# A change to a kernel

A Trainium2 kernel in raw Bass. Each change is traced through the code before it is run; then its result is given, and at the end why.

## The inputs

From the reference program:

~~~python
D_MODEL = 1024
BATCH = 1
SEQ = 256
DEPTH = 1
DEC_BATCH = 1
DEC_SEQ = 2048
PAST_LEN = 256
GRID_W = 64
CONV_DIM = 512
CONV_WIDTH = 31
N_HEADS = 8
QK_NOPE = 64
QK_ROPE = 32
V_DIM = 64
Q_LORA = 256
KV_LORA = 128
N_EXPERTS = 16
EXPERT_FF = 512
EC_FACTOR = 2
ROPE_BASE = 10000.0
Q_BLOCK = 128
EPS = 1e-6
IN_SIZES = (2 * CONV_DIM, Q_LORA, KV_LORA, QK_ROPE, 2 * D_MODEL)
IN_COLS = sum(IN_SIZES)
IN_SPLITS = tuple(int(s) for s in np.cumsum(IN_SIZES)[:-1])
kernel_name = 'hybrid_conformer_mla_ec_moe_diffusion_step'
~~~

The reference program's inputs, by name, type and shape:

~~~text
x_prompt: float32 [1, 256, 1024]
x_sample: float32 [1, 2048, 1024]
cache_ckv: float32 [1, 1, 256, 128]
cache_kpe: float32 [1, 1, 256, 32]
c: float32 [1, 1024]
c_ctx: float32 [1024]
w_ada: float32 [1, 1024, 6144]
b_ada: float32 [1, 6144]
norm1: float32 [1, 1024]
w_in: float32 [1, 1024, 3488]
conv_dw: float32 [1, 31, 512]
conv_dw_b: float32 [1, 512]
conv_ln_g: float32 [1, 512]
conv_ln_b: float32 [1, 512]
w_conv_out: float32 [1, 512, 1024]
q_norm: float32 [1, 256]
w_qb: float32 [1, 256, 768]
kv_norm: float32 [1, 128]
w_kvb: float32 [1, 128, 1024]
w_o_mla: float32 [1, 512, 1024]
w_out: float32 [1, 1024, 1024]
norm2: float32 [1, 1024]
w_router: float32 [1, 1024, 16]
w_e_gate: float32 [1, 16, 1024, 512]
w_e_up: float32 [1, 16, 1024, 512]
w_e_down: float32 [1, 16, 512, 1024]
final_norm: float32 [1024]
~~~

## The kernel

This version passes the check below. Parts that the changes do not touch are left out, as marked.

~~~python
# ... lines 1 to 3 stand in the diff
from concourse import mybir
F32 = mybir.dt.float32
F32R = mybir.dt.float32r
BF16 = mybir.dt.bfloat16
U32 = mybir.dt.uint32
ACT = mybir.ActivationFunctionType
ALU = mybir.AluOpType
AX = mybir.AxisListType
P = 128
D = 1024
KD = D // P
S = 2048
PR = 256
T = S + PR
PAST = 256
KEYS = PAST + T
BLK = 512
# ... lines 21 to 26 left out
H = 8
# ... lines 28 to 30 left out
E = 16
FF = 512
CAP = 2 * S // E
CAPP = 2 * PR // E
LIST = 64
EPS = 1e-6
W1 = 2
# ... lines 38 to 51 left out
class Scope:
    def __init__(self, nc, ctx, tag):
        self.nc, self.ctx, self.tag, self.numbers = nc, ctx, tag, []
        ctx.callback(self.zero_sems)
    def sb(self, name, shape, dt=F32):
        return self.ctx.enter_context(self.nc.sbuf_tensor(f"{self.tag}_{name}", shape, dt))
    def ps(self, name, shape):
        return self.ctx.enter_context(self.nc.psum_tensor(f"{self.tag}_{name}", shape, F32))
    def sem(self, name):
        sem = self.ctx.enter_context(self.nc.semaphore(f"{self.tag}_{name}"))
        self.numbers.append(sem.num)
        return sem
    def sems(self, name, n):
        return [self.sem(f"{name}{k}") for k in range(n)]
# ... lines 66 to 77 left out
def front_phase(nc, t, hT_hi, hT_lo, w_first, ident, silu, kept):
    AU = 16
    NBL = len(BLOCKS)
    PAIRS = T // P // 2
# ... lines 82 to 88 left out
    AT = {jb: n for n, jb in enumerate(OUT)}
# ... lines 90 to 92 left out
    PO = 3
    with ExitStack() as ctx:
        p = Scope(nc, ctx, "fr")
        raw = p.sb("raw", [P, KD, P])
        w_hi, w_lo = p.sb("w_hi", [P, 2, KD, P], F32R), p.sb("w_lo", [P, 2, KD, P], F32R)
# ... lines 98 to 113 left out
        po = p.ps("po", [P, PO, BLK])
# ... lines 115 to 483 left out
def latents_phase(nc, t, V, ident, raw, room, other, wc_hi, wc_lo):
    NBL = len(BLOCKS)
    RING, PO, SA, SD = 2, 5, 4, 2
# ... lines 487 to 492 left out
    AT = {o: n for n, o in enumerate(OUT)}
    TAKES, ROPES, STAGED, ROTATED = [], [], [], []
# ... lines 495 to 500 left out
    with ExitStack() as ctx:
# ... lines 502 to 520 left out
        po = p.ps("po", [P, PO, BLK])
# ... lines 522 to 532 left out
        with nc.Block() as block:
# ... lines 534 to 651 left out
            def _(pe):
# ... lines 653 to 670 left out
                def project(o):
# ... lines 672 to 690 left out
                    else:
                        at = {"n": 4 * (i // 2) + i % 2, "r": 4 * i + 2, "p": 4 * i + 3}[kind]
                        m = slice(at * P, (at + 1) * P)
                        for k in range(2):
                            x_hi, x_lo = qn_hi[:, k, tok:tok + size], qn_lo[:, k, tok:tok + size]
# ... lines 696 to 723 left out
            def _(pool):
# ... lines 725 to 732 left out
                def low(b):
# ... lines 734 to 748 left out
            def _(dve):
# ... lines 750 to 765 left out
                def low(b):
# ... lines 767 to 770 left out
                def rotate(b, i):
                    o = (b, "r", i)
                    tok, n = BLOCKS[b]
                    s, first, at = ROTATED.index(o), ROPES.index(o), AT[o]
# ... lines 775 to 807 left out
def attention_phase(nc, t, V, ident, raw, c_ld, room, other, wc_hi, wc_lo, wo_hi, wo_lo, banks, mixed, norm, eps,
# ... lines 809 to 813 left out
    BH = NB + 1
# ... lines 815 to 818 left out
    AT = {4 + 5 * r // 2: r for r in range(PIECES)}
# ... lines 820 to 857 left out
    with ExitStack() as ctx:
# ... lines 859 to 912 left out
        def max_unit(m, half):
            _, b, c = STEPS[m]
            first = 2 * (c % 2) + half if paired(m) else 2 * half
# ... lines 916 to 919 left out
        with nc.Block() as block:
# ... lines 921 to 1211 left out
            def _(dve):
# ... lines 1213 to 1257 left out
                def divide(j):
                    dve.wait_ge(sum_mm, j + 1)
                    first = BH * (H - 1)
# ... lines 1261 to 1330 left out
def mix_phase(nc, t, raw, c_ld, m_ld, wc_hi, wc_lo, wo_hi, wo_lo, w1_hi, w1_lo, banks, mixed, norm, eps,
              c_hi, c_lo, sq, inv, o, pm, inv_ld, o_st):
    M = D // P
    NBL = len(BLOCKS)
    RING, GRING = 6, 4
    with ExitStack() as ctx:
# ... lines 1337 to 1353 left out
        mm_done, gated, mix_done = (p.sem(n) for n in ("mm_done", "gated", "mix_done"))
# ... lines 1355 to 1370 left out
        with nc.Block() as block:
# ... lines 1372 to 1430 left out
            def _(pool):
                def low(b, x, hi, lo, high, made, done, used):
# ... lines 1433 to 1509 left out
            def _(dve):
# ... lines 1511 to 1533 left out
                def center(b):
                    n = BLOCKS[b][1]
                    dve.wait_ge(mean_mm, b)
                    for k in range(CT):
                        dve.tensor_tensor(c[:, b % 2, k, 0:n], c[:, b % 2, k, 0:n], mean[:, 0:n], ALU.subtract).then_inc(cent_done, 1)
# ... lines 1539 to 1550 left out
                for i in range(2 * M * NBL):
                    b, r, m = part_of(i)
                    late = 2 if b == 0 else 0
# ... lines 1554 to 1563 left out
            def _(pe):
# ... lines 1565 to 1577 left out
                for i in range(MADE, 2 * M * NBL):
                    b, r, m = part_of(i)
                    n = BLOCKS[b][1]
                    late = 2 if b == 0 else 0
# ... lines 1582 to 1589 left out
                    for k in range(CT):
# ... lines 1591 to 1593 left out
                            pe.wait_ge(c_lo_done, CT * (b - 1) + k + 1)
                        for q, (a, e) in enumerate(((0, 0), (1, 0), (0, 1))):
# ... lines 1596 to 1602 stand in the diff
    ROUNDS = 15
    with ExitStack() as ctx:
# ... lines 1605 to 1611 stand in the diff
        m_raw = [raw[:, (1 - i) * 2 * D:(2 - i) * 2 * D].rearrange("p (k n) -> p k n", k=KD) for i in range(2)]
        m_hi, m_lo = p.sb("m_hi", [P, 2, KD, 2 * P], F32R), p.sb("m_lo", [P, 2, KD, 2 * P], F32R)
# ... lines 1614 to 1621 left out
        ex, aff = p.sb("ex", [P, 2, E]), p.sb("aff", [P, 2, E])
        po = p.ps("po", [P, 2, D])
        tp = p.ps("tp", [P, D])
        lbank = p.ps("lbank", [P, BLK])
        quarters, lg = lbank[:, 0:2 * P], lbank[:, 2 * P:2 * P + 2 * E].rearrange("p (v e) -> p v e", v=2)
        at = p.ps("at", [E, 2, P])
        raw_at = [wraw[:, 0], wraw[:, 1], y[:, 0], y[:, 1], hT[:, 0].rearrange("p k n -> p (k n)"),
                  hT[:, 1].rearrange("p k n -> p (k n)")]
        w_ld, wr_ld = p.sems("w_ld", KD - W1), p.sem("wr_ld")
        rows_ld = p.sem("rows_ld")
        x_ld, x2_st, h_st = p.sems("x_ld", 2), p.sems("x2_st", 2), p.sems("h_st", 2)
        w_hi_done, w_lo_done = p.sem("w_hi_done"), p.sems("w_lo_done", 2)
# ... lines 1634 to 1636 left out
        gain_done, mm_done, gated, x2_done = (p.sem(n) for n in ("gain_done", "mm_done", "gated", "x2_done"))
# ... lines 1638 to 1648 left out
        cand, low = k.sb("cand", [P, 4], U32), k.sb("low", [P, 1])
        reach = k.sb("reach", [P, 4])
        bits = k.sb("bits", [P, ROUNDS, 4], U32)
        same, before, stride = k.sb("same", [P, P]), k.sb("before", [P, P]), k.sb("stride", [P, E])
# ... lines 1653 to 1661 left out
        over3 = x[:, 0, 0:3 * QUARTERS * LIST].rearrange("p (c n) -> p c n", c=3)
# ... lines 1663 to 1673 stand in the diff
            k.sem(n) for n in ("atp_done", "turned", "tab_done", "tail", "sums_done", "listed_done", "list_st"))
        def pipeline(eng, step, loop=True):
# ... lines 1676 to 1687 left out
        with nc.Block() as block:
            @block.sync
            def _(sp):
                def load_m(i, slot):
# ... lines 1692 to 1695 left out
                    sp.dma_start(m_raw[slot], t["mixed"][:, bass.ds(i * 2 * P, 2 * P)].rearrange("(k p) n -> p k n", p=P)
                                 ).then_inc(m_ld[slot], 16)
                def load_x(i, u):
                    sp.dma_start(x[:, u], t["x"][bass.ds((2 * i + u) * P, P), :]).then_inc(x_ld[u], 16)
                for k in range(KD - W1):
                    if k == 2:
                        load_m(1, 1)
                    sp.dma_start(raw_at[k], t["w_out"][(W1 + k) * P:(W1 + k + 1) * P, :]).then_inc(w_ld[k], 16)
# ... lines 1704 to 1718 left out
                sp.dma_start(slots, t["rank_slots"]).then_inc(slots_ld, 16)
# ... lines 1720 to 1726 left out
                def step(c, slot, prev, old):
# ... lines 1728 to 1737 left out
                    for u in range(2):
# ... lines 1739 to 1742 left out
                        sp.dma_start(t["x2"][bass.ds(j * P, P), :], y[:, u]).then_inc(x2_st[u], 16)
                        if i + 1 < PAIRS:
                            load_x(i + 1, u)
                    for u in range(2):
                        j = 2 * i + u
                        sp.wait_ge(h_done, j + 1)
                        sp.dma_start(t["h2"][bass.ds(j * P, P), :], h[:, u]).then_inc(h_st[u], 16)
                pipeline(sp, step, loop=False)
# ... lines 1751 to 1758 stand in the diff
                sp.wait_ge(list_st, 16 * QUARTERS)
                for u in range(2):
                    sp.wait_ge(x2_st[u], 16 * PAIRS)
                    sp.wait_ge(h_st[u], 16 * PAIRS)
            @block.scalar
            def _(act):
                def split_m(i, slot, half):
                    act.wait_ge(m_ld[slot], 16 * half + 16)
                    wait(act, mm_done, 2 * i - 2)
                    act.activation(m_hi[:, slot], m_raw[slot], ACT.Copy).then_inc(m_hi_done, 1)
                act.wait_ge(m_ld[0], 16)
                for ks in HALVES:
                    act.activation(m_hi[:, 0, ks], m_raw[0][:, ks], ACT.Copy).then_inc(first_hi, 1)
                for k in range(KD - W1):
                    act.wait_ge(w_ld[k], 16)
                    act.activation(w2_hi[:, k], raw_at[k], ACT.Copy).then_inc(w_hi_done, 1)
# ... lines 1775 to 1777 left out
                for dst, src in ((same_b, same[:]), (before_b, before[:]), (stride_b, stride[:])):
                    act.activation(dst, src, ACT.Copy).then_inc(same_done, 1)
                def copy_quarters(i):
                    act.wait_ge(quarters_done, i + 1)
                    act.activation(lps[:], quarters, ACT.Copy).then_inc(lps_done, 1)
                def copy_h(j, i, u):
                    act.wait_ge(tp_done, j + 1)
                    wait(act, quarters_done, i)
                    act.activation(hT[:, u], tp[:].rearrange("p (k n) -> p k n", k=KD), ACT.Copy).then_inc(hT_done, 1)
# ... lines 1787 to 1824 left out
                copy_aff(LAST - 1)
# ... lines 1826 to 1831 stand in the diff
                copy_aff(LAST)
                act.wait_ge(slots_ld, 16)
                act.activation(slots_b, slots, ACT.Copy).then_inc(same_done, 1)
                act.wait_ge(max_done, QUARTERS * LIST // 8)
                act.activation(listed[:, :, :, 1], val[:], ACT.Copy).then_inc(listed_done, 1)
            @block.gpsimd
            def _(pool):
                for k in range(0, KD - W1, 2):
                    pool.wait_ge(w_hi_done, k + 1)
                    pool.tensor_tensor(w2_lo[:, k], raw_at[k], w2_hi[:, k].bitcast(F32), ALU.subtract).then_inc(w_lo_done[0], 1)
# ... lines 1842 to 1857 left out
                pool.wait_ge(affT_done, LAST)
# ... lines 1859 to 1864 stand in the diff
                    dve.wait_ge(m_hi_done, i)
                    dve.tensor_tensor(m_lo[:, slot], m_raw[slot], m_hi[:, slot].bitcast(F32), ALU.subtract
                                      ).then_inc(m_lo_done, 1)
                for half, ks in enumerate(HALVES):
                    dve.wait_ge(first_hi, half + 1)
                    dve.tensor_tensor(m_lo[:, 0, ks], m_raw[0][:, ks], m_hi[:, 0, ks].bitcast(F32), ALU.subtract).then_inc(first_lo, 1)
                for k in range(1, KD - W1, 2):
                    dve.wait_ge(w_hi_done, k + 1)
                    dve.tensor_tensor(w2_lo[:, k], raw_at[k], w2_hi[:, k].bitcast(F32), ALU.subtract).then_inc(w_lo_done[1], 1)
# ... lines 1874 to 1879 left out
                def gated_sum(j, i, u, s):
                    dve.wait_ge(mm_done, j + 1)
                    wait(dve, x2_st[u], 16 * i)
                    dve.tensor_tensor(y[:, u], po[:, u], gate[:, s], ALU.mult).then_inc(gated, 1)
# ... lines 1884 to 1896 left out
                def largest(i):
                    dve.wait_ge(lg_done, i + 1)
                    dve.tensor_reduce(top[:], lg, AX.X, ALU.max, negate=True).then_inc(top_done, 1)
                def affinities(i):
                    dve.wait_ge(ex_done, 2 * i + 2)
                    wait(dve, aff_done, 2 * i)
                    dve.reciprocal(einv[:], esum[:]).then_inc(einv_done, 1)
                    dve.wait_ge(einv_done, i + 1)
                    wait(dve, at_done, i)
                    for v in range(2):
                        dve.tensor_scalar(aff[:, v], ex[:, v], einv[:, v:v + 1], None, ALU.mult).then_inc(aff_done, 1)
# ... lines 1908 to 1944 left out
                dve.memset(tab[:], 0.0).then_inc(tab_done, 1)
                dve.memset(count[:, 0:1], float(LIST)).then_inc(count_done, 1)
                dve.wait_ge(const_ld, 16 * 6)
                dve.tensor_copy(cand[:], bits[:, 0]).then_inc(cand_done, 1)
                sort_round(QUARTERS - 2, 0)
                largest(LAST - 2)
                for r in range(1, 3):
                    sort_round(QUARTERS - 2, r)
                affinities(LAST - 2)
                for r in range(3, 7):
                    sort_round(QUARTERS - 2, r)
                largest(LAST - 1)
                sort_round(QUARTERS - 2, 7)
                affinities(LAST - 1)
                gated_sum(2 * LAST, LAST, 0, 1)
                def prompt_round(r):
                    if r == 0:
                        dve.wait_ge(affT_done, PAIRS)
# ... lines 1963 to 1970 left out
                def token_numbers():
# ... lines 1972 to 1975 left out
                def tab_prompt():
                    dve.wait_ge(turned, 1)
                    dve.wait_ge(tab_done, 1)
                    dve.tensor_copy(tab[0:CAPP, :, 2, 0].bitcast(U32), tbank[0:CAPP, 0]).then_inc(tab_done, 1)
                    dve.tensor_copy(tab[:, :, 2, 1], tbank[:, 1]).then_inc(tab_done, 1)
                    dve.tensor_copy(tab[:, :, 3, 0].bitcast(U32), tbank[:, 2]).then_inc(tab_done, 1)
                beside = {r: [lambda n=n: sort_round(QUARTERS - 1, n) for n in ns]
                          for r, ns in {1: (1,), 2: (2, 3), 5: (4, 5), 6: (6,), 7: (7,)}.items()}
# ... lines 1984 to 1997 stand in the diff
                    for c in range(3):
                        dve.tensor_scalar(over3[:, c], aff4[:].rearrange("p q n -> p (q n)"),
                                          cand[:, c + 1:c + 2].bitcast(F32), None, ALU.is_ge, ALU.add, accum_out=count[:, c + 1:c + 2]
                                          ).then_inc(count_done, 1)
                    for work in beside.get(r, ()):
                        work()
                    dve.wait_ge(total_done, r + 1)
                    dve.scalar_tensor_tensor(out=reach[:], in0=total, scalar=float(CAP), in1=cand[:].bitcast(F32),
                                             op0=ALU.is_ge, op1=ALU.mult).then_inc(reach_done, 1)
                    dve.wait_ge(reach_done, r + 1)
# ... lines 2008 to 2014 stand in the diff
                        dve.wait_ge(tail, steps_done[0])
                    op(*args, **kw).then_inc(tail, 1)
                    steps_done[0] += 1
                dve.wait_ge(count_done, 3 * ROUNDS + 1)
                for n, compare in enumerate((ALU.is_gt, ALU.is_ge)):
                    dve.tensor_scalar(over3[:, n], aff4[:].rearrange("p q n -> p (q n)"), low[:], None, compare).then_inc(tail, 1)
# ... lines 2021 to 2040 left out
                dve.tensor_tensor(pos[:], place, base[:], ALU.add).then_inc(tail, 1)
            @block.tensor
            def _(pe):
                def dense(j, i, slot, u, between=()):
# ... lines 2045 to 2047 left out
                    for k in range(KD):
                        if isinstance(i, int) and i == 0 and u == 0 and k % 4 == 0:
                            pe.wait_ge(first_lo, k // 4 + 1)
                        if isinstance(i, int) and i == 0 and u == 0 and k >= W1:
                            pe.wait_ge(w_lo_done[(k - W1) % 2], (k - W1) // 2 + 1)
# ... lines 2053 to 2061 left out
                    mm.then_inc(mm_done, 1)
# ... lines 2063 to 2103 left out
                def turn_tables():
                    pe.wait_ge(hT_done, 2 * PAIRS)
# ... lines 2106 to 2108 left out
                    pe.transpose(tbank[:, 2], quarter[:].rearrange("e g n -> e (g n)"), ident[0:E, 0:E]).then_inc(turned, 1)
                def totals(r):
                    pe.wait_ge(count_done, 3 * r + 4)
                    wait(pe, reach_done, r)
# ... lines 2113 to 2129 left out
                for r in range(1, ROUNDS):
# ... lines 2131 to 2133 left out
                        turn(2 * LAST + 1, 1)
                    if r == 7:
# ... lines 2136 to 2142 stand in the diff
                turn_tables()
                pe.wait_ge(gated, 2 * PAIRS)
# ... lines 2145 to 2152 left out
                for q in range(QUARTERS):
                    pe.wait_ge(tail, 10 + q)
                    for i in range(2):
                        cols = slice(i * P, (i + 1) * P)
                        pe.matmul(place[:, i], past[:, q, cols], stride_b, start=(q == 0), stop=False, skip_group_check=True)
# ... lines 2158 to 2164 stand in the diff
    TOK = CAP + CAPP
    QD = D // 4
    M = FF // P
# ... lines 2168 to 2179 stand in the diff
        gate, gate3 = p.sb("gate", [P, D]), p.sb("gate3", [P, QD])
        idx_g, idx_s = p.sb("idx_g", [P, 2, 4], U32), p.sb("idx_s", [P, 2, 4], U32)
        val_s = p.sb("val_s", [P, 2, 4])
        bank = [p.ps("g", [P, BLK]), p.ps("u", [P, BLK])]
        py, y3 = p.ps("py", [P, 2, D]), p.ps("y3", [P, QD])
        turn_bank = [bank[0][:], bank[1][:]] + [py[:, i, n * BLK:(n + 1) * BLK] for i in range(2) for n in range(2)]
# ... lines 2186 to 2199 stand in the diff
        xq = p.sb("xq", [P, QD])
        sum_l, mean_l, root_l, rstd_l = (p.sb(n, [P, 3]) for n in ("sum_l", "mean_l", "root_l", "rstd_l"))
        norm_ld, fx_ld, f_st, row_ld, row_st = (
            p.sem("norm_ld"), p.sems("fx_ld", U), p.sems("f_st", U), p.sems("row_ld", 3), p.sems("row_st", 3))
# ... lines 2204 to 2207 left out
        tab_ld = p.sems("tab_ld", 5)
# ... lines 2209 to 2223 left out
        with nc.Block() as block:
            @block.sync
            def _(sp):
                def load_gates():
                    sp.dma_start(gate[:], t["mod"][0, 5 * D:6 * D].partition_broadcast(P)).then_inc(gate_ld, 16)
                    for g in range(4):
# ... lines 2230 to 2248 stand in the diff
                for g in range(4):
# ... lines 2250 to 2259 left out
            def _(pool):
                def gather(e, u):
                    pool.wait_ge(pick_done, e + 1)
                    pool.sem_inc(may_issue, 1)
                    for i, (_, n) in enumerate(SL):
                        pool.indirect_dma_start(xg[0:n, i], None, t["h2"], bass.IndirectOffsetOnAxis(ap=idx_g[0:n, u, i:i + 1], axis=0)
                                                ).then_inc(xg_ld[i], 16)
                def scatter(e, u):
# ... lines 2268 to 2270 left out
                    pool.sem_inc(may_issue, 1)
# ... lines 2272 to 2277 left out
                def split_gu(q, slot):
                    pool.wait_ge(ghi_done, q + 1)
                    pool.tensor_tensor(gu_lo[:, slot], raw_gu[:, slot], gu_hi[:, slot].bitcast(F32), ALU.subtract
                                       ).then_inc(glo_done, 1)
# ... lines 2282 to 2286 left out
                def gather_rows():
# ... lines 2288 to 2291 left out
                    pool.sem_inc(may_issue, 1)
                    for i in range(2):
                        pool.indirect_dma_start(xg[:, i], None, t["x2"], bass.IndirectOffsetOnAxis(ap=idx_s[:, 1, i:i + 1], axis=0)
                                                ).then_inc(row_ld[i], 16)
# ... lines 2296 to 2306 stand in the diff
                    for m in range(M):
# ... lines 2308 to 2310 left out
                        if not (last and m == M - 1) and not (first and m == 0):
                            split_gu(M * e + m + 1, (m + 1) % 2)
                        if m == 1 and not first:
# ... lines 2314 to 2326 left out
                pool.sem_inc(may_issue, 1)
# ... lines 2328 to 2336 left out
            def _(act):
                def split_gu(q, slot, half):
                    act.wait_ge(gu_ld[slot], 16 * half + 16)
                    wait(act, u_mm, q - 1)
                    act.activation(gu_hi[:, slot], raw_gu[:, slot], ACT.Copy).then_inc(ghi_done, 1)
                def x_hi_part(e, i, half, u):
                    n = SL[i][1]
                    act.wait_ge(tp_done, 6 * e + 2 * i + half + 1)
                    act.activation(x_hi[:, u, 4 * half:4 * half + 4, SL[i][0]:SL[i][0] + n],
                                   turned_in(e, i, half)[:, 0:4 * n].rearrange("p (k n) -> p k n", k=4), ACT.Copy).then_inc(xhi_done, 1)
                def squares(n):
# ... lines 2348 to 2350 left out
                    wait(act, rstd_done, n - U + 1)
# ... lines 2352 to 2359 stand in the diff
                def expert(e, u, first, last):
                    for m in range(M):
                        q, slot = M * e + m, m % 2
                        if not (last and m == M - 1) and not (first and m == 0):
                            split_gu(q + 1, (m + 1) % 2, 2 * e + (m + 1) // 2)
                        act.wait_ge(d_ld[m], 16 * e + 16)
                        if not (first and m < 2):
                            act.wait_ge(d_mm, q - 1)
                        act.activation(d_hi[:, slot], raw_d[:, m], ACT.Copy).then_inc(dhi_done, 1)
# ... lines 2369 to 2373 left out
                        act.activation(act_g[:], bank[0][:, 0:TOK], ACT.Silu).then_inc(silu_done, 1)
                        act.wait_ge(hid_done, q + 1)
                        act.activation(h_hi[:, slot], hid[:, slot, 0:CAP], ACT.Copy).then_inc(hhi_done, 1)
# ... lines 2377 to 2394 left out
            def _(dve):
                def pick(e, u):
                    wait_tab(dve, e)
                    for i in range(3):
                        wait(dve, xg_ld[i], 16 * (e - 1))
# ... lines 2400 to 2408 left out
                def x_lo_part(e, i, half, u):
# ... lines 2410 to 2412 left out
                    dve.tensor_tensor(x_lo[part], turned_in(e, i, half)[:, 0:4 * n].rearrange("p (k n) -> p k n", k=4),
                                      x_hi[part].bitcast(F32), ALU.subtract).then_inc(xlo_done, 1)
                def scale_y(e, u):
                    dve.wait_ge(d_mm, M * e + M)
# ... lines 2417 to 2424 left out
                def normed(n):
# ... lines 2426 to 2430 left out
                    dve.reciprocal(rstd[:, u:u + 1], root[:, u:u + 1]).then_inc(rstd_done, 1)
# ... lines 2432 to 2440 stand in the diff
                        x_lo_part(0, i, half, 0)
                def expert(e, u, first, last):
                    for m in range(M):
# ... lines 2444 to 2448 left out
                        dve.wait_ge(dhi_done, q + 1)
                        dve.tensor_tensor(d_lo[:, slot], raw_d[:, m], d_hi[:, slot].bitcast(F32), ALU.subtract
                                          ).then_inc(dlo_done, 1)
# ... lines 2452 to 2457 left out
                        if not (first and m < 2):
                            dve.wait_ge(hhi_done, q - 1)
                            dve.wait_ge(hlo_done, q - 1)
                            dve.wait_ge(d_mm, q - 1)
                        dve.tensor_tensor(hid[:, slot], bank[1][:, 0:TOK], act_g[:], ALU.mult).then_inc(hid_done, 1)
# ... lines 2463 to 2497 left out
            def _(pe):
# ... lines 2499 to 2504 left out
                def down(slot, first_piece, last_piece):
                    for i in range(2):
                        for h, w in ((h_hi, d_hi), (h_hi, d_lo), (h_lo, d_hi)):
                            for n in range(2):
                                pe.matmul(py[:, i, n * BLK:(n + 1) * BLK], h[:, slot, i * P:(i + 1) * P],
                                          w[:, slot, n * BLK:(n + 1) * BLK],
                                          start=(first_piece and h is h_hi and w is d_hi),
                                          stop=(last_piece and h is h_lo))
                def down_prompt(slot, piece):
                    for g in range(4):
                        mm = pe.matmul(y3[g * CAPP:(g + 1) * CAPP, :], hid[:, slot, CAP:TOK], raw_d[:, piece, g * QD:(g + 1) * QD],
                                       start=(piece == 0), stop=(piece == M - 1), skip_group_check=True)
                    mm.then_inc(d_mm, 1)
                def keep_busy(count):
# ... lines 2519 to 2533 stand in the diff
                            elif m > 1 and not last:
                                pe.wait_ge(xlo_done, 6 * e + 6 + 2 * (m - 1) - 1 + g)
                            wait(pe, (silu_done, hid_done)[g], q)
                            for k in range(KD):
                                for w, x in ((gu_hi, x_hi), (gu_lo, x_hi), (gu_hi, x_lo)):
                                    mm = pe.matmul(bank[g][:, 0:TOK], w[:, slot, g, k], x[:, u, k],
                                                   start=(k == 0 and w is gu_hi and x is x_hi),
                                                   stop=(k == KD - 1 and x is x_lo))
                            mm.then_inc((g_mm, u_mm)[g], 1)
                        if m > 0 and not last:
                            pe.wait_ge(xlo_done, 6)
                            pe.wait_ge(silu_done, q + 1)
                            pe.wait_ge(xg_ld[m - 1], 16 * e + 32)
                            turn(e + 1, m - 1, 0, 1 - u)
                        if not (first and m == 0):
                            pe.wait_ge(hlo_done, q)
                            pe.wait_ge(dlo_done, q)
# ... lines 2551 to 2561 left out
                pe.wait_ge(dlo_done, M * E)
# ... lines 2563 to 2568 left out
def program(nc, t, upto=99):
    with ExitStack() as ctx:
        ident = ctx.enter_context(nc.sbuf_tensor("identity", [P, P], F32))
        silu = ctx.enter_context(nc.sbuf_tensor("silu", [P, KD, 2], F32))
        tab = ctx.enter_context(nc.sbuf_tensor("tab", [P, E, 4, 2], F32))
        pos = ctx.enter_context(nc.sbuf_tensor("pos", [P, 2, E], U32))
        with ExitStack() as hold:
            hT_hi = hold.enter_context(nc.sbuf_tensor("hT_hi", [P, KD, T], F32R))
            with ExitStack() as early:
                w_first = early.enter_context(nc.sbuf_tensor("w_first", [P, 2 * KD, 2, BLK], F32))
            hT_lo = hold.enter_context(nc.sbuf_tensor("hT_lo", [P, KD, T], F32R))
# ... lines 2580 to 2589 stand in the diff
                wc_hi = split.enter_context(nc.sbuf_tensor("wc_hi", [P, CT, D], F32R))
                wc_lo = split.enter_context(nc.sbuf_tensor("wc_lo", [P, CT, D], F32R))
                wo_hi, wo_lo = (room[:, i * CT * D:(i + 1) * CT * D].rearrange("p (k d) -> p k d", d=D) for i in range(2))
                V = split.enter_context(nc.sbuf_tensor("V", [P, H, KEYS // P, DV], F32))
# ... lines 2594 to 2596 left out
                inv_ld, norm_ld = (split.enter_context(nc.semaphore(name)) for name in ("inv_ld", "norm_ld"))
                o_st = [split.enter_context(nc.semaphore(f"o_st{k}")) for k in range(2)]
# ... lines 2599 to 2602 left out
                eps = split.enter_context(nc.sbuf_tensor("eps", [P, 1], F32))
                q_lo1 = split.enter_context(nc.sbuf_tensor("q_lo1", [P, T], F32R))
                k_lo1 = split.enter_context(nc.sbuf_tensor("k_lo1", [P, KEYS], F32R))
                c_hi, c_lo = (x[:, 0:CT * BLK].rearrange("p (k n) -> p k n", n=BLK) for x in (q_lo1, k_lo1))
                banks = split.enter_context(nc.psum_tensor("banks", [P, 8, BLK], F32))
                attention_phase(nc, t, V, ident, raw, c_ld, room, other, wc_hi, wc_lo, wo_hi, wo_lo, banks, mixed, norm, eps,
                                q_lo1, k_lo1, c_hi, c_lo, sq, inv, inv_ld, norm_ld, o_st)
# ... lines 2610 to 2618 stand in the diff
    "sums": [H, T], "inverse": [H, T], "ranked": [S * E, 2], "mixed": [D, T], "x2": [T, D], "h2": [T, D],
}
def rotary_constants():
# ... lines 2622 to 2627 left out
    first = d % half < half // 2
# ... lines 2629 to 2643 left out
def laid_out(i):
# ... lines 2645 to 2663 left out
    w_gate_up = np.stack([i["w_e_gate"][0], i["w_e_up"][0]]).reshape(2, E, KD, P, FF // P, P)
    w_gate_up = w_gate_up.transpose(1, 4, 3, 0, 2, 5).reshape(E * FF // P, P, 2, KD, P)
# ... lines 2666 to 2711 left out
~~~

## The check

Each version is built for the chip and then run in the instruction-level simulator with its race detector on. The run must end, and the outputs must be finite and agree with the reference within bounds. A version can fail by a data race, a semaphore race, a deadlock, NaN or inf, wrong values, a read of memory that it has not written, or a refusal by the build. The simulator fills memory that was never written with NaN and refuses most reads of bytes that still belong to an earlier tile. The race detector takes semaphore waits and drains, with what follows from them, as order. Queue order serves between TensorE's matmuls and transposes, except in the row-tile case below; on another engine it does not order a compute instruction's write after an earlier compute instruction's read, whatever the distance. It also counts as data races, when nothing orders them, two engines on one PSUM bank and 32-partition quadrant, reads included; two matmuls from different row tiles of one tiling mode into one bank and quadrant; and two Pool instructions in which different Q7 cores both read or both write the same 16 partitions, the cores being counted from each operand's start partition. A wait on an engine's compute instruction covers its earlier compute instructions. Most reads of SBUF or PSUM bytes last written under another tensor's name are refused, padding included.

## Change 1, to the kernel above

~~~diff
--- before.py
+++ after.py
@@ -1,3 +1,4 @@
+import collections
 from contextlib import ExitStack
 import numpy as np
 import concourse.bass as bass
@@ -1596,7 +1597,12 @@
                             mm = pe.matmul(parts[:, i % RING, 0:n], w[a][:, k, cols], x[e][:, k, 0:n],
                                            start=(k == 0 and q == 0), stop=(k == CT - 1 and q == 2))
                     mm.then_inc(mm_done, 1)
-def out_phase(nc, t, tab, pos, ident, raw, m_ld, w1_hi, w1_lo, gu_ld):
+FirstExpert = collections.namedtuple("FirstExpert", "gu_ld d_ld ghi_done glo_done")
+def expert_buffers(raw, late):
+    gu_hi, gu_lo = (late[:, i * 4 * D:(i + 1) * 4 * D].rearrange("p (s g k n) -> p s g k n", s=2, g=2, k=KD) for i in range(2))
+    raw_d = raw[:, 0:4 * D].rearrange("p (m d) -> p m d", d=D)
+    return gu_hi, gu_lo, raw_d
+def out_phase(nc, t, tab, pos, ident, raw, m_ld, w1_hi, w1_lo, late, first):
     PAIRS = T // P // 2
     LAST = PAIRS - 1
     QUARTERS, LISTS = 4, P // E
@@ -1605,7 +1611,10 @@
         p = Scope(nc, ctx, "op")
         affT = p.sb("affT", [E, T])
         wraw = p.sb("wraw", [P, 2, D])
-        w2_hi, w2_lo = p.sb("w_hi", [P, KD - W1, D], F32R), p.sb("w_lo", [P, KD - W1, D], F32R)
+        w2_hi, w2_lo = (late[:, i * (KD - W1) * D:(i + 1) * (KD - W1) * D].rearrange("p (k d) -> p k d", d=D)
+                        for i in range(2))
+        gu_hi, gu_lo, raw_d = expert_buffers(raw, late)
+        raw_gu = raw[:, 0:4 * D].rearrange("p (s g k n) -> p s g k n", s=2, g=2, k=KD)
         w_hi = [w1_hi[:, k] for k in range(W1)] + [w2_hi[:, k] for k in range(KD - W1)]
         w_lo = [w1_lo[:, k] for k in range(W1)] + [w2_lo[:, k] for k in range(KD - W1)]
         gate, gain, shift = p.sb("gate", [P, 2, D]), p.sb("gain", [P, 2, D]), p.sb("shift", [P, 2, D])
@@ -1663,11 +1672,12 @@
         past = x[:, 1, 0:QUARTERS * CAP // 2].bitcast(BF16).rearrange("p (q n) -> p q n", q=QUARTERS)
         sums = po[:, 0, 0:E]
         total, ahead, off_sum = sums[:, 0:4], sums[:, 4:4 + QUARTERS], sums[:, 8:8 + QUARTERS]
+        digits = po[:, 0, 2 * E:2 * E + 4 * ROUNDS].bitcast(U32).rearrange("p (r c) -> p r c", c=4)
         tbank = tp[:, 0:3 * E].rearrange("p (v e) -> p v e", v=3)
         place = po[:, :, BLK:BLK + E]
         aff_ld, aff_pool_ld, const_ld = k.sems("aff_ld", QUARTERS), k.sems("aff_pool_ld", 2), k.sem("const_ld")
         same_done, max_done, at_sorted, cut_done = k.sem("same_done"), k.sem("max_done"), k.sem("at_sorted"), k.sem("cut_done")
-        reach_done, slots_ld = k.sem("reach_done"), k.sem("slots_ld")
+        reach_done, slots_ld, digits_done = k.sem("reach_done"), k.sem("slots_ld"), k.sem("digits_done")
         count_done, total_done, low_done, cand_done = (
             k.sem(n) for n in ("count_done", "total_done", "low_done", "cand_done"))
         atp_done, turned, tab_done, tail, sums_done, listed_done, list_st = (
@@ -1751,8 +1761,10 @@
                 step(LAST // 2, 0, True, True)
                 for q in range(2):
                     sp.wait_ge(m_lo_done, PAIRS - 2 + q)
-                    sp.dma_start(raw[:, q * 2 * D:(q + 1) * 2 * D].rearrange("p (g k n) -> p g k n", g=2, k=KD),
-                                 t["w_gate_up"][q]).then_inc(gu_ld[q], 16)
+                    sp.dma_start(raw_gu[:, q], t["w_gate_up"][q]).then_inc(first.gu_ld[q], 16)
+                for m in range(FF // P):
+                    sp.wait_ge(first.glo_done, m + 1)
+                    sp.dma_start(raw_d[:, m], t["w_down"][m * P:(m + 1) * P, :]).then_inc(first.d_ld[m], 16)
                 sp.wait_ge(listed_done, QUARTERS + 1)
                 for q in range(QUARTERS):
                     sp.dma_start(t["ranked"].rearrange("(q p n) c -> q p n c", q=QUARTERS, p=P)[q], listed[:, q]).then_inc(list_st, 16)
@@ -1826,6 +1838,10 @@
                 squares(2 * LAST, LAST, 0)
                 copy_h(2 * LAST, LAST, 0)
                 squares(2 * LAST + 1, LAST, 1)
+                act.wait_ge(mm_done, 2 * PAIRS)
+                for q in range(2):
+                    act.wait_ge(first.gu_ld[q], 16)
+                    act.activation(gu_hi[:, q], raw_gu[:, q], ACT.Copy).then_inc(first.ghi_done, 1)
                 copy_h(2 * LAST + 1, LAST, 1)
                 copy_quarters(LAST)
                 exponentials(LAST)
@@ -1859,6 +1875,11 @@
                 load_lists(QUARTERS - 1, range(LISTS // 2 + 1, LISTS, 2), aff_pool_ld[1])
                 shifted(2 * LAST, 0, 1)
                 shifted(2 * LAST + 1, 1, 1)
+                for q in range(2):
+                    pool.wait_ge(first.ghi_done, q + 1)
+                    for g in range(2):
+                        pool.tensor_tensor(gu_lo[:, q, g], raw_gu[:, q, g], gu_hi[:, q, g].bitcast(F32), ALU.subtract
+                                           ).then_inc(first.glo_done, 1)
             @block.vector
             def _(dve):
                 def split_m(i, slot):
@@ -1984,14 +2005,17 @@
                 beside[0] = [lambda: normed(2 * LAST, 0, 1, lambda: sort_round(QUARTERS - 1, 0))]
                 beside[3] = [lambda: gated_sum(2 * LAST + 1, LAST, 1, 1)]
                 beside[4] = [lambda: normed(2 * LAST + 1, 1, 1)]
-                beside[8] = [lambda: largest(LAST), token_numbers]
-                beside[9] = [lambda: affinities(LAST)]
+                beside[8] = [lambda: largest(LAST)]
+                beside[9] = []
+                beside[10] = [lambda: affinities(LAST), token_numbers]
                 for n in range(CAPP // 8):
                     beside[11 + n] = [lambda n=n: prompt_round(n)]
                 beside[14].append(prompt_lists)
                 dve.wait_ge(aff_ld[QUARTERS - 1], 16 * (LISTS - LISTS // 4))
                 dve.wait_ge(aff_pool_ld[1], 16 * (LISTS // 4))
                 dve.wait_ge(x2_done, 2 * LAST + 1)
+                dve.tensor_copy(digits, bits[:]).then_inc(digits_done, 1)
+                dve.wait_ge(digits_done, 1)
                 for r in range(ROUNDS):
                     dve.wait_ge(cand_done, r + 1)
                     wait(dve, total_done, r)
@@ -2008,7 +2032,7 @@
                     dve.tensor_reduce(low[:], reach[:], AX.X, ALU.max).then_inc(low_done, 1)
                     dve.wait_ge(low_done, r + 1)
                     if r + 1 < ROUNDS:
-                        dve.tensor_scalar(cand[:], bits[:, r + 1], low[:].bitcast(U32), None, ALU.bitwise_or).then_inc(cand_done, 1)
+                        dve.tensor_scalar(cand[:], digits[:, r + 1], low[:].bitcast(U32), None, ALU.bitwise_or).then_inc(cand_done, 1)
                 steps_done = [0]
                 def tail_step(*args, op=None, **kw):
                     if steps_done[0]:
@@ -2136,7 +2160,7 @@
                         router(LAST)
                     if r == 8:
                         logits(LAST)
-                    if r == 10:
+                    if r == 11:
                         turn_aff(LAST)
                     totals(r)
                 pe.wait_ge(reach_done, ROUNDS)
@@ -2158,7 +2182,7 @@
                         mm = pe.matmul(place[:, i], past[:, q, cols], less[:, q], start=False, stop=(q == QUARTERS - 1),
                                        skip_group_check=True)
                 mm.then_inc(sums_done, 1)
-def moe_phase(nc, t, tab, pos, ident, raw, gu_ld):
+def moe_phase(nc, t, tab, pos, ident, raw, other, late, first):
     U, SAMPLE, TILES = 9, S // P, T // P
     BEFORE, LATE, LATER = 4, 9, 13
     ORDER = [*range(SAMPLE, TILES), *range(SAMPLE)]
@@ -2168,12 +2192,13 @@
     SL = ((0, P), (P, P), (CAP, CAPP))
     with ExitStack() as ctx:
         p = Scope(nc, ctx, "moe")
-        raw_gu = raw[:, 0:4 * D].rearrange("p (s g k n) -> p s g k n", s=2, g=2, k=KD)
-        raw_d = p.sb("raw_d", [P, M, D])
-        gu_hi, gu_lo = p.sb("gu_hi", [P, 2, 2, KD, P], F32R), p.sb("gu_lo", [P, 2, 2, KD, P], F32R)
-        d_hi, d_lo = p.sb("d_hi", [P, 2, D], F32R), p.sb("d_lo", [P, 2, D], F32R)
+        raw_gu = p.sb("raw_gu", [P, 2, 2, KD, P])
+        gu_hi, gu_lo, raw_d = expert_buffers(raw, late)
+        gu_ld, d_ld, ghi_done, glo_done = first
+        d_hi, d_lo = (late[:, (8 + 2 * i) * D:(10 + 2 * i) * D].rearrange("p (s d) -> p s d", d=D) for i in range(2))
         xg = p.sb("xg", [P, 3, D])
-        x_hi, x_lo = p.sb("x_hi", [P, 2, KD, TOK], F32R), p.sb("x_lo", [P, 2, KD, TOK], F32R)
+        x_hi = other[:, 0:2 * KD * TOK].rearrange("p (u k n) -> p u k n", u=2, k=KD)
+        x_lo = p.sb("x_lo", [P, 2, KD, TOK], F32R)
         act_g, hid = p.sb("act_g", [P, TOK]), p.sb("hid", [P, 2, TOK])
         h_hi, h_lo = p.sb("h_hi", [P, 2, CAP], F32R), p.sb("h_lo", [P, 2, CAP], F32R)
         yo, yo3 = p.sb("yo", [P, 2, D]), p.sb("yo3", [P, QD])
@@ -2186,14 +2211,13 @@
         def turned_in(e, i, half):
             return turn_bank[2 * i + half] if isinstance(e, int) and e == 0 else turn_bank[half]
         gate_ld = p.sem("gate_ld")
-        d_ld = p.sems("d_ld", M)
-        ghi_done, glo_done, dhi_done, dlo_done = (p.sem(n) for n in ("ghi_done", "glo_done", "dhi_done", "dlo_done"))
+        dhi_done, dlo_done = p.sem("dhi_done"), p.sem("dlo_done")
         pick_done, pick_s_done, xg_ld, y_st = p.sem("pick_done"), p.sem("pick_s_done"), p.sems("xg_ld", 3), p.sems("y_st", 3)
         tp_done, xhi_done, xlo_done = p.sem("tp_done"), p.sem("xhi_done"), p.sem("xlo_done")
         g_mm, u_mm, d_mm = p.sem("g_mm"), p.sem("u_mm"), p.sem("d_mm")
         silu_done, hid_done, hhi_done, hlo_done, y_done = (
             p.sem(n) for n in ("silu_done", "hid_done", "hhi_done", "hlo_done", "y_done"))
-        may_issue, looked = p.sem("may_issue"), p.sem("looked")
+        may_issue = p.sem("may_issue")
         fx, fsq = p.sb("fx", [P, U, D]), p.sb("fsq", [P, 2, D])
         norm, norm3, qsame = p.sb("norm", [P, D]), p.sb("norm3", [P, QD]), p.sb("qsame", [P, P])
         sumsq, meansq, root, rstd = (p.sb(n, [P, U]) for n in ("sumsq", "meansq", "root", "rstd"))
@@ -2230,19 +2254,20 @@
                         sp.dma_start(gate3[g * CAPP:(g + 1) * CAPP, :],
                                      t["mod"][1, 5 * D + g * QD:5 * D + (g + 1) * QD].partition_broadcast(CAPP)).then_inc(gate_ld, 16)
                 def load(e, u, first, last):
+                    if first:
+                        for i in range(3):
+                            sp.wait_ge(xg_ld[i], 16)
+                        for m in range(2, M):
+                            sp.dma_start(raw_gu[:, m % 2], t["w_gate_up"][m]).then_inc(gu_ld[m % 2], 16)
+                            sp.wait_ge(gu_ld[m % 2], 32)
+                        load_gates()
+                        return
                     for m in range(M):
                         q = M * e + m
-                        if first and m == 2:
-                            load_gates()
-                        if not (first and m < 2):
-                            sp.wait_ge(glo_done, q - 1)
-                            sp.dma_start(raw_gu[:, m % 2], t["w_gate_up"][bass.ds(q, 1)].rearrange("o p g k n -> (o p) g k n")
-                                         ).then_inc(gu_ld[m % 2], 16)
-                        if first and m == 0:
-                            for i in range(3):
-                                sp.wait_ge(xg_ld[i], 16)
-                        if not first:
-                            sp.wait_ge(d_mm, q - 3)
+                        sp.wait_ge(glo_done, q + 1)
+                        sp.dma_start(raw_gu[:, m % 2], t["w_gate_up"][bass.ds(q, 1)].rearrange("o p g k n -> (o p) g k n")
+                                     ).then_inc(gu_ld[m % 2], 16)
+                        sp.wait_ge(d_mm, q - 3)
                         sp.dma_start(raw_d[:, m], t["w_down"][bass.ds(q * P, P), :]).then_inc(d_ld[m], 16)
                 pairs(sp, load)
                 sp.dma_start(norm[:], t["final_norm"].partition_broadcast(P)).then_inc(norm_ld, 16)
@@ -2296,11 +2321,8 @@
                     pool.indirect_dma_start(xq[:], None, t["x2"].rearrange("t (g n) -> (t g) n", g=4),
                                             bass.IndirectOffsetOnAxis(ap=idx_s[:, 1, 3:4], axis=0)).then_inc(row_ld[2], 16)
                 look_up(0)
-                pool.sem_inc(looked, 1)
                 gather(0, 0)
                 look_up(1)
-                pool.wait_ge(glo_done, 1)
-                split_gu(1, 1)
                 look_up(2)
                 look_up(3)
                 def expert(e, u, first, last):
@@ -2352,8 +2374,6 @@
                     act.activation(fsq[:, n % 2], fx[:, u], ACT.Square, accum_out=sumsq[:, u:u + 1]).then_inc(sq_done, 1)
                     act.wait_ge(ms_done, n + 1)
                     act.activation(root[:, u:u + 1], meansq[:, u:u + 1], ACT.Sqrt).then_inc(root_done, 1)
-                split_gu(0, 0, 0)
-                split_gu(1, 1, 0)
                 for i in range(3):
                     for half in range(2):
                         x_hi_part(0, i, half, 0)
@@ -2432,9 +2452,6 @@
                     dve.wait_ge(rstd_done, n + 1)
                     dve.scalar_tensor_tensor(out=fx[:, u], in0=fx[:, u], scalar=rstd[:, u:u + 1], in1=norm[:],
                                              op0=ALU.mult, op1=ALU.mult).then_inc(f_done, 1)
-                dve.wait_ge(ghi_done, 1)
-                dve.wait_ge(looked, 1)
-                dve.tensor_tensor(gu_lo[:, 0], raw_gu[:, 0], gu_hi[:, 0].bitcast(F32), ALU.subtract).then_inc(glo_done, 1)
                 pick(0, 0)
                 for i in range(3):
                     for half in range(2):
@@ -2519,15 +2536,17 @@
                     for i in range(count):
                         pe.matmul(y3[:, 0:P], ident[:], ident[:], start=True, stop=True)
                 pe.wait_ge(pick_done, 1)
-                keep_busy(10)
+                keep_busy(13)
                 for i in range(3):
                     pe.wait_ge(xg_ld[i], 16)
                     for half in range(2):
                         turn(0, i, half, 0)
+                    if i != 1:
+                        keep_busy(3)
                 def expert(e, u, first, last):
                     for m in range(M):
                         q, slot = M * e + m, m % 2
-                        pe.wait_ge(glo_done, q + 1)
+                        pe.wait_ge(glo_done, q + 3)
                         for g in range(2):
                             if m == 0:
                                 pe.wait_ge(xlo_done, 6 * e + 6)
@@ -2580,10 +2599,12 @@
             front_phase(nc, t, hT_hi, hT_lo, w_first, ident, silu, ctx)
         if upto <= 2: return
         raw = ctx.enter_context(nc.sbuf_tensor("raw", [P, KEYS + T], F32))
-        gu_ld = [ctx.enter_context(nc.semaphore(f"gu_ld{k}")) for k in range(2)]
+        other = ctx.enter_context(nc.sbuf_tensor("other", [P, 2 * KEYS], F32R))
+        first = FirstExpert(*([ctx.enter_context(nc.semaphore(f"{name}{k}")) for k in range(n)]
+                              for name, n in (("gu_ld", 2), ("d_ld", FF // P))),
+                            *(ctx.enter_context(nc.semaphore(name)) for name in ("ghi_done", "glo_done")))
         with ExitStack() as hold:
             c_ld, m_ld = ([hold.enter_context(nc.semaphore(f"{name}{k}")) for k in range(2)] for name in ("c_ld", "m_ld"))
-            other = hold.enter_context(nc.sbuf_tensor("other", [P, 2 * KEYS], F32R))
             w1_hi, w1_lo = (other[:, i * W1 * D:(i + 1) * W1 * D].rearrange("p (k d) -> p k d", d=D) for i in range(2))
             with ExitStack() as split:
                 room = split.enter_context(nc.sbuf_tensor("room", [P, 2 * T + 2 * KEYS], F32R))
@@ -2610,9 +2631,10 @@
                 if upto <= 4: return
                 mix_phase(nc, t, raw, c_ld, m_ld, wc_hi, wc_lo, wo_hi, wo_lo, w1_hi, w1_lo, banks, mixed, norm, eps,
                           c_hi, c_lo, sq, inv, o, pm, inv_ld, o_st)
-            out_phase(nc, t, tab, pos, ident, raw, m_ld, w1_hi, w1_lo, gu_ld)
+            late = ctx.enter_context(nc.sbuf_tensor("late", [P, 12 * D], F32R))
+            out_phase(nc, t, tab, pos, ident, raw, m_ld, w1_hi, w1_lo, late, first)
         if upto <= 6: return
-        moe_phase(nc, t, tab, pos, ident, raw, gu_ld)
+        moe_phase(nc, t, tab, pos, ident, raw, other, late, first)
 SCRATCH = {
     "mod": [2, ADA], "gates": [2 * D, T], "misc": [4 * P, T], "conv": [CONV, T],
     "qn": [H * NOPE, T], "qr": [H * ROPE, T], "k": [H * NOPE, KEYS], "kpe": [ROPE, KEYS], "o": [H * DV, T],
~~~

### Trace

1. Hunks in order.
 - `collections` import, `FirstExpert`, `expert_buffers`: gu_hi = late[0:4D], gu_lo = late[4D:8D], raw_d = raw[0:4D].
 - out_phase: w2_hi = late[0:6D], w2_lo = late[6D:12D]; raw_gu over raw[0:4D].
 - `digits` in po bank 0, columns 32 to 91; semaphore `digits_done`.
 - SP: gu loads, then four w_down loads into raw_d behind `glo_done`.
 - ACT and Pool: expert 0's gu splits for q = 0, 1.
 - DVE: `token_numbers` and `affinities(LAST)` move to round 10; `digits` is filled and read. PE: `turn_aff(LAST)` moves to r = 11.
 - moe_phase: raw_gu is a new tensor; d_hi/d_lo are late[8D:12D]; x_hi lies in `other`; `looked` goes; the load waits change; prologue splits go; `keep_busy` 13 and 3; PE waits `glo_done` q + 3.
 - program: `other` and `late` live in ctx, with eight shared semaphores.

2. Does ACT write gu_hi over weights still in use? gu_hi covers w2_hi's first 4D, and gu_lo covers the last 2D of w2_hi and the first 2D of w2_lo. PAIRS = 2304/128/2 = 9. ACT has `act.wait_ge(mm_done, 2 * PAIRS)` = 18, and dense increments once per 128-token tile, so every dense matmul is finished. Pool waits on `first.ghi_done`, which follows that wait. The w2_lo writers were waited for by the matmuls through `w_lo_done`. Ordered.

3. Are the bytes of raw free for the gu load? Slot 1 is raw[0:2D] and slot 0 is raw[2D:4D]. Pair 7 used slot 1 and pair 8 slot 0. Pair 0 counts on `first_lo`, so m_lo_done 7 and 8 mark pairs 7 and 8. The waits `PAIRS - 2 + q` are 7 and 8, as needed.

4. raw_d shares these bytes with raw_gu. raw_gu[q, g] starts at (2q + g)D and raw_d[m] at mD, so m = 2q + g. Pool increments `glo_done` in the order (0,0), (0,1), (1,0), (1,1). SP waits m + 1 before loading m: m = 0 at 1, m = 3 at 4. Pool's read is finished then, and ACT's read of the whole q was finished before Pool's wait on ghi_done passed. No overwrite is early.

5. Could the new ACT waits close a cycle? They stand after `squares(2 * LAST + 1, LAST, 1)`, which needs x2 of the last tile, hence the gated product of the last dense; so mm_done 18 does not depend on anything later on ACT. gu_ld comes from SP after `step(LAST // 2, 0, True, True)`. If that step waits for the last h_done, h comes from Pool's `shifted(2 * LAST + 1, 1, 1)`, after DVE's `normed` in round 4, which needs those squares but not `copy_h(2 * LAST + 1...)`. Pool's gu splits stand after both shifted calls. SP's wait on glo_done then ends with Pool, and only the list stores stand behind it. The chain is acyclic.

6. Round moves. PE does logits(LAST) at r = 8, DVE largest(LAST) at beside[8]. ACT's exponentials follow, and affinities(LAST) waits for `ex_done` in beside[10]. PE reaches r = 11 after totals(10), and turn_aff(LAST) stands before totals(11). DVE's beside[11] is prompt_round(0), waiting `affT_done` PAIRS. That needs ACT's copy_aff(LAST), which needs turn_aff, which needs the affinities of round 10. DVE issued those before it waited for total_done 11, so round 11 can finish. CAPP // 8 = 4 places prompt rounds at 11 to 14. The body of token_numbers is left out; it still precedes prompt_lists at 14.

7. Is `digits` legal and safe in PSUM? 4·15 = 60 columns from 32, inside the 512 columns of bank 0, apart from sums at 0 to 15. The copy is U32, a 4-byte write, as the Trainium skill's PSUM page requires; the bitwise_or has one PSUM tensor, with `low` in SBUF. `const_ld` was waited for, so bits is written.
 A totals matmul with start clears has_written bits over the bank. That PSUM page says only bits are cleared and the unwritten data stay, so digits survives.

8. Bank conflict on bank 0? Before the copy, PE's dense for u = 0 ended at the mm_done wait in gated_sum(2 * LAST); the u = 1 dense writes banks 2 and 3. totals(0) waits count_done 4, which follows `dve.wait_ge(digits_done, 1)`. In round r, digits[r + 1] is read after `low_done`, hence after total_done; the read increments cand_done, DVE waits cand_done r + 2 next round, counts, and PE waits 3(r + 1) + 4 before totals(r + 1). Round 13 reads digits[14], the last. The other round work shown uses lbank, tp, at and po[:, 1]. No overlap.

9. moe counts. out_phase leaves ghi_done 2, glo_done 4, gu_ld 16 each, d_ld 16 each. Pool's q = 2 split waits ghi_done 3, which ACT's q = 2 split gives; after split q, glo_done is q + 3. PE waits q + 3: q = 0 at 3 and q = 1 at 4 are met; q = 2 at 5; q = 63 at 66, exactly reached.
 SP for q = 4 waits glo_done 5, the split of q = 2 in the same slot. For q = 63 it waits 64, the split of 61. gu_ld: ACT at e = 0, m = 1 asks half 1 = 32, given by the first load; m = 3 asks 48, given by q = 4.
 raw_d for q = 4 waits d_mm 1, its last user. d_ld for e = 0 is 16 already.

10. Removed blocks: Pool's split_gu(1, 1), ACT's two prologue splits and DVE's q = 0 subtract go together, their products now made in out_phase under the tensor name `late`. The increment and wait on `looked` both go. keep_busy writes y3 only, by PE, before piece 0 restarts it. No stranded wait is printed.

11. Names and extents. x_hi needs 2·8·288 = 4608 columns; other has 5120, and it is written by ACT before PE reads it. raw_gu's slots are DMA-written before ACT's gu_ld 32. Shared semaphores are outside every Scope's numbers, so the list that Scope keeps does not include them. `late` enters ctx while hold holds only semaphores.

12. Space in moe, bytes per partition. ident, silu, tab, pos 1216; raw 19456; other 20480; late 49152; raw_gu 16384; xg 12288; x_lo 18432; act_g and hid 3456; h 4096; yo, yo3 9216; gates 5120; idx and val 96; fx 36864; fsq 8192; norm, norm3, qsame 5632; small columns about 200; xq 1024. Total near 211300 against about 208 KiB, the usable figure of the SBUF page. The change added 2048. Lines 2204 to 2207, 2209 to 2223 and whatever front_phase keeps are left out, so a further tensor of somewhat over 1 KiB would be needed to overflow; none is printed.

13. Weighing: no fault was followed to an end. The riskiest access is raw_d's DMA over raw_gu, closed by `sp.wait_ge(first.glo_done, m + 1)`; next is digits beside totals in bank 0, closed by the cand_done and count_done waits. The remaining doubt is the narrow space margin and the unseen token_numbers. The forecast is that it passes.

Verdict before the run: it passes the check (chance of passing: 82 in 100).

### Result

The version passed the check. It also gave the right result on a Trainium2 chip.

## Why change 1 passed

A near version failed with a data race:

~~~text
PsumBankConflict: PSUM bank conflict (core 0): DVE WRITE(op_lbank) and the earlier Activation READ(op_lbank) both use PSUM bank 6, partitions 0-31, and nothing orders them: the earlier instruction is Activation instruction #1307 and engine DVE is only synchronized with Activation instructions through #1306.
Prior Instruction I-21463 : ACT Activation wait:S[op_quarters_done]>=7 out=[dt.float32@op_lps_set:[[256, 128], [1, 256]]] in=[dt.float32@op_lbank_set:[[512, 128], [1, 256]], 0, 1, 0] func=ActivationFunctionType.Copy  update:S[op_lps_done]++1
[cut]
~~~

From that version to this one:

~~~diff
--- before.py
+++ after.py
@@ -1634,5 +1634,4 @@
         lbank = p.ps("lbank", [P, BLK])
         quarters, lg = lbank[:, 0:2 * P], lbank[:, 2 * P:2 * P + 2 * E].rearrange("p (v e) -> p v e", v=2)
-        digits = lbank[:, 3 * P:3 * P + 4 * ROUNDS].bitcast(U32).rearrange("p (r c) -> p r c", c=4)
         at = p.ps("at", [E, 2, P])
         raw_at = [wraw[:, 0], wraw[:, 1], y[:, 0], y[:, 1], hT[:, 0].rearrange("p k n -> p (k n)"),
@@ -1674,4 +1673,5 @@
         sums = po[:, 0, 0:E]
         total, ahead, off_sum = sums[:, 0:4], sums[:, 4:4 + QUARTERS], sums[:, 8:8 + QUARTERS]
+        digits = po[:, 0, 2 * E:2 * E + 4 * ROUNDS].bitcast(U32).rearrange("p (r c) -> p r c", c=4)
         tbank = tp[:, 0:3 * E].rearrange("p (v e) -> p v e", v=3)
         place = po[:, :, BLK:BLK + E]
@@ -1968,5 +1968,4 @@
                 dve.wait_ge(const_ld, 16 * 6)
                 dve.tensor_copy(cand[:], bits[:, 0]).then_inc(cand_done, 1)
-                dve.tensor_copy(digits, bits[:]).then_inc(digits_done, 1)
                 sort_round(QUARTERS - 2, 0)
                 largest(LAST - 2)
@@ -2016,4 +2015,5 @@
                 dve.wait_ge(aff_pool_ld[1], 16 * (LISTS // 4))
                 dve.wait_ge(x2_done, 2 * LAST + 1)
+                dve.tensor_copy(digits, bits[:]).then_inc(digits_done, 1)
                 dve.wait_ge(digits_done, 1)
                 for r in range(ROUNDS):
~~~

The riskiest new access is `digits`, a PSUM table that DVE writes once and then reads in every round but the last. Between two engines, PSUM is judged by bank and 32-partition quadrant, so free columns alone do not protect one engine's access from another's; the check states this rule and the PSUM skill page gives it too.

The near version kept the table in `lbank` and wrote it just before `sort_round(QUARTERS - 2, 0)`. ACT's `copy_quarters` reads `quarters` from that same bank. The message names that read: it waits for `op_quarters_done` at 7, so i = 6 = LAST - 2, and it writes `op_lps`. It is ACT #1307, while DVE was synchronized only through #1306. The `const_ld` wait just above says nothing of that read.

Here the table is `po[:, 0, 2 * E:2 * E + 4 * ROUNDS]`, in a bank that no printed ACT instruction touches. The copy comes after `gated_sum(2 * LAST, LAST, 0, 1)`, which waited for mm_done 17, so the last dense product into that half is complete. Then `totals(r)` waits for count_done 3r + 4, and DVE counts round r only after `cand_done` r + 1, which from round 1 on the preceding read of `digits` increments; before round 0, `dve.wait_ge(digits_done, 1)` covers the copy. DVE reads again only after `total_done`. Both directions are therefore ordered. The matmul's start clears bits, not data, by the PSUM page, so the table outlives all 15 rounds.

The trace in hindsight. The trace was right, and step 8 decided it: it put `digits` by bank and followed mm_done, count_done, cand_done and total_done both ways. Step 7 supplied the other half, that the data survive a start. The counts hold on recount: glo_done ends at 4 + 62 = 66, q = 4 waits for 5, and the printed moe tensors sum to 211296 of about 212,800 bytes, with 2048 added.

Step 5 ("If that step waits") rests on a left-out part of `step`, since its `h_done` wait is printed but the lines that set its pair are not, step 6 on the unseen body of `token_numbers`, and step 12 on unlisted tensors; the pass settles these three for the build and the simulator. Step 13 ranked the raw_d loads above `digits`, though the near version broke at `digits`.

To carry over. When a change puts a table in spare columns of a PSUM bank, list every other engine's reads and writes of that whole bank and quadrant over the table's lifetime, the earlier ones before its write included, and find the wait or explicit drain that orders each one against the table's write and reads.
